# A change to a kernel

A Trainium2 kernel in raw Bass. Each change is traced through the code before it is run; then its result is given, and at the end why.

## The inputs

From the reference program:

~~~python
D_MODEL = 1024
BATCH = 1
SEQ = 512
DEPTH = 1
DEC_BATCH = 8
DEC_SEQ = 1
PAST_LEN = 4096
PAGE_SIZE = 128
A_HEADS = 8
A_HEAD_DIM = 64
A_WIDTH = A_HEADS * A_HEAD_DIM
DECAY_RANK = 64
ICLR_RANK = 64
GATE_RANK = 128
GN_EPS = 64e-5
B_HEADS = 8
B_HEAD_DIM = 64
B_WIDTH = B_HEADS * B_HEAD_DIM
Q_BLOCK = 128
SHIFT_COLS = 3 * A_WIDTH + DECAY_RANK + ICLR_RANK + GATE_RANK
FOX_COLS = 3 * B_WIDTH + B_HEADS
GATE_COLS = 2 * D_MODEL
IN_COLS = SHIFT_COLS + FOX_COLS + GATE_COLS
A_SPLITS = [A_WIDTH, 2 * A_WIDTH, 3 * A_WIDTH, 3 * A_WIDTH + DECAY_RANK, 3 * A_WIDTH + DECAY_RANK + ICLR_RANK]
PEER_HEADS = 8
PEER_N_KEYS = 128
PEER_N_EXPERTS = PEER_N_KEYS * PEER_N_KEYS
PEER_TOPK = 16
PEER_QDIM = 256
PEER_HALF = PEER_QDIM // 2
PEER_BLOCK = 128
DN_ALPHA = (2.0 * DEPTH) ** 0.25
DN_BETA = (8.0 * DEPTH) ** -0.25
LN_EPS = 1e-5
kernel_name = 'rwkv7_fox_peer_hybrid_step'
~~~

The reference program's inputs, by name, type and shape:

~~~text
x_prompt: float32 [1, 512, 1024]
x_sample: float32 [8, 1, 1024]
cache_k: float32 [1, 320, 128, 8, 64]
cache_v: float32 [1, 320, 128, 8, 64]
cache_logf: float32 [1, 320, 128, 8]
state_wkv: float32 [1, 8, 8, 64, 64]
state_shift: float32 [1, 8, 1792]
page_table: int32 [8, 32]
c_prompt: float32 [1, 1024]
c_sample: float32 [8, 1024]
w_ada: float32 [1, 1024, 6144]
b_ada: float32 [1, 6144]
w_in: float32 [1, 1024, 5384]
mu_shift: float32 [1, 1792]
w0: float32 [1, 512]
w2_decay: float32 [1, 64, 512]
a0: float32 [1, 512]
a2_iclr: float32 [1, 64, 512]
g2_gate: float32 [1, 128, 512]
k_k: float32 [1, 512]
k_a: float32 [1, 512]
r_k: float32 [1, 8, 64]
ln_x_w: float32 [1, 512]
ln_x_b: float32 [1, 512]
b_forget: float32 [1, 8]
w_up_a: float32 [1, 512, 1024]
w_up_b: float32 [1, 512, 1024]
w_o: float32 [1, 1024, 1024]
ln1_g: float32 [1, 1024]
ln1_b: float32 [1, 1024]
peer_wq: float32 [1, 1024, 2048]
peer_keys1: float32 [1, 128, 128]
peer_keys2: float32 [1, 128, 128]
peer_u: float32 [1, 16384, 1024]
peer_v: float32 [1, 16384, 1024]
ln2_g: float32 [1, 1024]
ln2_b: float32 [1, 1024]
~~~

## The kernel

This version passes the check below. Parts that the changes do not touch are left out, as marked.

~~~python
from contextlib import ExitStack
import numpy as np
import concourse.bass as bass
from concourse import mybir
P = 128
D = 1024
KD = D // P
T = 512
NT = T // P
NS = 8
TT = T + NS
H = 8
# ... lines 13 to 15 left out
SHIFT = 3 * W + 64 + 64 + 128
MS = SHIFT // P
# ... lines 18 to 23 left out
RING = 8
# ... lines 25 to 28 left out
PH = 8
KEYS = 128
TOP = 16
SLOTS = PH * TOP
# ... lines 33 to 39 left out
CONST = {}
# ... lines 41 to 46 left out
CONST_COLS = _at
CONST_B = CONST["causal"][0]
CONST_C = CONST["headones"][0]
PAR = {}
# ... lines 51 to 53 left out
    PAR[_name] = (_at, _n)
    _at += _n
PAR_ROWS = _at
# ... lines 57 to 60 left out
        at, n = CONST[name]
# ... lines 62 to 82 left out
(LOAD, PROJ, SAMPLE, FOX, PRE, STATE, CHAIN, MIX, OUT, QUERY, PEER) = range(11)
# ... lines 84 to 86 left out
        at, moved = 0, True
# ... lines 88 to 95 left out
BUFFERS = [
    ("const", CONST_B, LOAD, PEER), ("const_b", CONST_C - CONST_B, LOAD, FOX),
    ("const_c", CONST_COLS - CONST_C, PRE, MIX), ("par", PAR_ROWS + 24, LOAD, MIX), ("c_t", KD * 9, LOAD, OUT),
    ("stats", 16, LOAD, PEER), ("eps", 2, LOAD, PEER),
# ... lines 100 to 106 stand in the diff
    ("q_t", NC * T, PROJ, FOX), ("k_t", NC * T, PROJ, FOX), ("v_rows", NT * W, PROJ, FOX),
    ("k_rows", W, PROJ, SAMPLE), ("f", TT, PROJ, FOX), ("f2", TT, PROJ, FOX), ("logf_out", NT * H, PROJ, SAMPLE),
    ("qs", W, PROJ, SAMPLE), ("ks", W, PROJ, SAMPLE), ("vs", W, PROJ, CHAIN), ("bf", 16, LOAD, PROJ),
    ("qb", NS * W, PROJ, SAMPLE), ("pages", RING * W, PROJ, CHAIN), ("scores", H * 256, PROJ, CHAIN),
    ("bias", H * 256, LOAD, SAMPLE), ("small", 649, SAMPLE, CHAIN),
    ("probs", 2 * T, FOX, FOX), ("probs_t", 2 * T, FOX, FOX), ("rowstat", 3 * NT * H, FOX, FOX),
    ("b_out", NC * TT, FOX, MIX),
    ("lora", 512 * 2, LOAD, PRE),
# ... lines 115 to 117 left out
    ("wkv", 2048, STATE, STATE), ("wkv_tmp", 2048, STATE, STATE), ("gate", NC * TT, PRE, MIX), ("lam", NC * NCH, PRE, CHAIN),
# ... lines 119 to 127 left out
    ("h2_t", KD * TT, OUT, QUERY), ("key_t", 2 * P, OUT, PEER), ("key_rows", 2 * P, OUT, OUT),
    ("qp", 16 * TT, QUERY, PEER), ("ta", 2048, QUERY, PEER), ("tb", 2048, QUERY, PEER),
    ("idx", 5 * SLOTS, QUERY, PEER), ("coef", 5 * SLOTS, QUERY, PEER), ("top", 1552, QUERY, PEER),
    ("rows", RING * D, PEER, PEER), ("diag", RING * P, PEER, PEER), ("stage", 4 * RING, PEER, PEER),
    ("ids_row", NS * PAGES, LOAD, CHAIN), ("ids_col", 2, LOAD, LOAD), ("svalue", 32, STATE, STATE),
    ("so_col", 32, STATE, STATE), ("idx_f", SLOTS, QUERY, PEER), ("idx_s", NS, PEER, PEER),
    ("coef_s", NS * NS, PEER, PEER), ("zero", P, PEER, PEER), ("gelu", 288, PEER, PEER),
]
def psum_jobs():
    jobs = []
    def ring(*names):
# ... lines 139 to 147 stand in the diff
    fixed(7, "zs")
    ring(*[f"shift{u}" for u in range(4)], *[f"krows{t}" for t in range(NT)], "logf")
    ring("s_new", "max_t", "max_b", "sum_b")
    for i in range(NT * H + 2):
        if i < NT * H:
            ring(f"qk{i}")
        if 1 <= i <= NT * H:
            ring(f"pt{i - 1}")
# ... lines 156 to 162 left out
    for gp in range(NG):
# ... lines 164 to 171 left out
        for lv in range(LEVELS):
            ring(f"iy{gp}_{lv}", *([f"inv{gp}_{lv}"] if lv < LEVELS - 1 else []), f"invt{gp}_{lv}")
        for n in (2 * gp, 2 * gp + 1):
            ring(f"r{n}", f"u{n}", f"oc{n}", f"st{n}")
    ring("state", f"vt{NG - 1}")
    ring(*[f"mean{c}" for c in range(NC)], "mean_s", *[f"var{c}" for c in range(NC)], "var_s")
    for br in "AB":
        fixed(6, f"gs{br}")
        fixed(7, f"us{br}")
        ring(*[f"{x}{br}{m}" for m in range(KD) for x in ("g", "u")])
    ring("keys", *[f"{x}{j}" for j in range(8) for x in ("an", "ab")])
# ... lines 183 to 190 stand in the diff
        fixed(7, f"y{t}_1")
    ring("tg", *[f"hb{b}_{u}" for b in range(NS) for u in range(2)])
    fixed(6, "ys_0")
    fixed(7, "ys_1")
    place, used, r = {}, [0] * 8, 0
    for name, bank in jobs:
# ... lines 197 to 201 left out
def hybrid_step(nc, x_prompt, x_sample, cache_k, cache_v, cache_logf, state_wkv, state_shift, page_table,
# ... lines 203 to 214 left out
    ds = bass.ds
# ... lines 216 to 219 left out
    with ctx:
# ... lines 221 to 223 left out
        def sem(name):
            return ctx.enter_context(nc.semaphore(name))
        def buf(name):
            at, n, _, _ = PLACE[name]
            return arena[:, at:at + n]
        def const(name):
# ... lines 230 to 236 left out
        par = buf("par")[:, 0:PAR_ROWS]
        par_more = buf("par")[:, PAR_ROWS:PAR_ROWS + 24]
        one_minus_mu, one_minus_ka = par_more[:, 0:MS], par_more[:, MS:MS + NC]
        def param(name, a=0, b=None):
            at, n = PAR[name]
            return par[:, at + a:at + (n if b is None else b)]
        def blocks(name, n):
            return buf(name).rearrange("p (n x) -> p n x", n=n)
        h_t = blocks("h_t", KD)
        c_t = blocks("c_t", KD)
        ada_t = blocks("ada_t", 16)
# ... lines 248 to 273 left out
        key_t, qp = blocks("key_t", 2), blocks("qp", 16)
        idx_u, idx_f, idx_s = buf("idx").bitcast(U32), buf("idx_f"), buf("idx_s").bitcast(U32)
        coef, coef_cols = blocks("coef", 5), buf("coef")
        coef_s, zero, gelu, eps = blocks("coef_s", NS), buf("zero"), buf("gelu"), buf("eps")
        gathered, diag = blocks("rows", RING), blocks("diag", RING)
        bank_full = [sem(f"bank_full{i}") for i in range(8)]
        bank_free = [sem(f"bank_free{i}") for i in range(8)]
        phase_end = sem("phase_end")
        vector_step, scalar_step, pool_step = sem("vector_step"), sem("scalar_step"), sem("pool_step")
        consts_in, x_in, c_in, par_in, shift_in = sem("consts_in"), sem("x_in"), sem("c_in"), sem("par_in"), sem("shift_in")
        ids_in, forget_in, logf_in = sem("ids_in"), sem("forget_in"), sem("logf_in")
        w_in_slot = [sem("w_in_slot0"), sem("w_in_slot1")]
        wf_in, lora_in = sem("wf_in"), sem("lora_in")
        w_used = [sem("w_used0"), sem("w_used1")]
        silu_ready, ada_ready, prefix_ready, tot_ready = sem("silu_ready"), sem("ada_ready"), sem("prefix_ready"), sem("tot_ready")
        prev_ready = sem("prev_ready")
# ... lines 290 to 292 left out
        page_loaded = [sem(f"page_loaded{j}") for j in range(RING)]
        page_free = [sem(f"page_free{j}") for j in range(RING)]
# ... lines 295 to 324 left out
        zero_ready = sem("zero_ready")
# ... lines 326 to 344 left out
        dots_kept = sem("dots_kept")
        row_in = [sem(f"row_in{j}") for j in range(RING)]
        row_free = [sem(f"row_free{j}") for j in range(RING)]
        diag_made = [sem(f"diag_made{j}") for j in range(RING)]
# ... lines 349 to 375 left out
        def full(e, job):
            bank, n = JOB[job]
            e.wait_ge(bank_full[bank], n + 1)
        def read(e, job):
            bank, n = JOB[job]
            e.wait_ge(bank_free[bank], n + 1)
        def bank(job):
            return bank_of[JOB[job][0]]
        def make_link(e, step):
            count = [0]
            def link(ins, job=None, signal=None, at=None):
                if job is not None:
                    ins.then_inc(bank_free[JOB[job][0]], 1)
                    e.wait_ge(bank_free[JOB[job][0]], JOB[job][1] + 1)
                elif signal is not None:
                    ins.then_inc(signal, 1)
                    e.wait_ge(signal, at)
                else:
                    count[0] += 1
                    ins.then_inc(step, 1)
                    e.wait_ge(step, count[0])
            def in_loop(i, turns, per):
                first, k = count[0], [0]
                count[0] += turns * per
                def link_in_loop(ins, wait=True):
                    k[0] += 1
                    assert k[0] <= per
                    ins.then_inc(step, 1)
                    if wait:
                        e.wait_ge(step, i * per + (first + k[0]))
                return link_in_loop
            link.in_loop = in_loop
            return link
        def end_phase(e, phase):
            e.drain().then_inc(phase_end, 1)
            e.wait_ge(phase_end, 3 * (phase + 1))
# ... lines 412 to 414 left out
        last_use = {**{f"ada{j}": f"ada{j}" for j in range(4)}, "q": "q3", "k": "k3", "v": "v3",
# ... lines 416 to 418 left out
                    **{f"wq{j}": f"pq{4 * j + 3}" for j in range(4)}}
        @block.sync
        def _(sp):
            def load(dst, src, signal):
                sp.dma_start(dst, src).then_inc(signal, 16)
# ... lines 424 to 426 left out
            def weights(*names):
                for name in names:
                    i = WJOB[name]
                    if i >= 2:
# ... lines 431 to 448 stand in the diff
            load(buf("bf")[0:8, 0:1], b_forget.rearrange("l h -> h l"), forget_in)
            load(buf("bf")[0:8, 8:16], b_forget.to_broadcast([8, H]), forget_in)
            load(buf("w_f").rearrange("p (k n) -> p k n", k=KD), win[:, :, FCOL:FCOL + H], wf_in)
            load(buf("lora")[0:64, 0:512], w2_decay.rearrange("l r n -> (l r) n"), lora_in)
            load(buf("lora")[64:128, 0:512], a2_iclr.rearrange("l r n -> (l r) n"), lora_in)
            load(buf("lora")[:, 512:1024], g2_gate.rearrange("l r n -> (l r) n"), lora_in)
            weights("ada2", "ada3", "q", "k", "v", "z0", "z1", "z2", "z3", "A0", "A1")
            for u in range(4):
                read(sp, f"shift{u}")
                n = min(4, MS - 4 * u) * P
# ... lines 459 to 461 left out
                sp.sem_inc(shift_stored, 1)
            nk = new_k_prompt.rearrange("l o (t p) h d -> p (l o t) (h d)", p=P)
            nv = new_v_prompt.rearrange("l o (t p) h d -> p (l o t) (h d)", p=P)
            for t in range(NT):
                read(sp, f"krows{t}")
                store(nk[:, t, :], buf("k_rows"))
                sp.wait_ge(stored, OUTPUTS[0])
                sp.sem_inc(krows_out, 1)
            store(nv, v_rows)
            read(sp, "logf")
            store(new_logf_prompt.rearrange("l o (t p) h -> p (l o t) h", p=P),
                  buf("logf_out").rearrange("p (t h) -> p t h", t=NT))
            store(new_k_sample.rearrange("l b o h d -> (l b o) (h d)"), buf("ks")[0:8, :])
            store(new_v_sample.rearrange("l b o h d -> (l b o) (h d)"), buf("vs")[0:8, :])
            store(new_logf_sample.rearrange("l b o h -> (l b o) h"), f[0:8, T:TT])
            sp.wait_ge(stored, OUTPUTS[0])
            sp.sem_inc(proj_stored, 1)
            sp.wait_ge(phase_end, 3 * (FOX + 1))
            load(buf("const_c"), consts[:, CONST_C:CONST_COLS], consts_in)
            sp.wait_ge(phase_end, 3 * (PRE + 1))
            load(buf("wkv"), state_wkv.rearrange("l b h (e i) j -> (l b h e) (i j)", e=2), state_in)
            for i in range(6):
                read(sp, f"svec{i}")
            load(scratch.rearrange("k b w -> b k w"), buf("snat")[0:8, :].rearrange("b (k w) -> b k w", k=6), heads_out)
            sp.wait_ge(heads_out, 16)
            heads = scratch.rearrange("k b (h n) -> (b h) k n", h=H)
            for e in range(2):
                load(buf("shead")[e:P:2, :].rearrange("p (k n) -> p k n", k=6), heads, heads_in)
            load(buf("svalue"), scratch[4, :, :].rearrange("b (h e n) -> (b h e) n", h=H, e=2), heads_in)
# ... lines 491 to 493 left out
            load(scratch_o.rearrange("b (h e n) -> (b h e) n", h=H, e=2), buf("so_col"), heads_out)
# ... lines 495 to 497 left out
            sp.sem_inc(wkv_stored, 1)
# ... lines 499 to 502 left out
            sp.sem_inc(wkv_stored, 1)
            weights("A2", "A3", "B0", "B1", "B2", "B3", "an0", "an1")
            sp.wait_ge(phase_end, 3 * (MIX + 1))
# ... lines 506 to 521 left out
        def _(pool):
# ... lines 523 to 527 left out
            pool.wait_ge(phase_end, 3 * (LOAD + 1))
            ids = buf("ids_row")[0:1, :].bitcast(I32)
            for past, cache in enumerate((cache_k, cache_v)):
                rows_of = cache.rearrange("l n s h d -> (l n) s (h d)")
                with pool.Fori(0, NS) as b:
                    with pool.Fori(0, PAGES // RING) as g:
                        for j in range(RING):
                            page = pool.value_load(ids[:, ds(b * PAGES + g * RING + j, 1)], min_val=0, max_val=POOL - 1)
                            pool.wait_ge(page_free[j], b * 4 + g + (1 + 32 * past))
                            pool.sem_inc(page_seen, 1)
# ... lines 538 to 542 left out
            pool.wait_ge(phase_end, 3 * (QUERY + 1))
            staged = [0]
            def experts(first, passes):
                n = len(passes)
                with pool.Fori(0, SLOTS // TOP) as i:
                    for half in range(2):
                        for k, (t, kind) in enumerate(passes):
                            nc.gpsimd.tensor_copy(
                                stage[:, 2 * RING * half + k:2 * RING * half + k + (RING - 1) * n + 1:n],
                                idx_u[:, ds(i * TOP + (t * SLOTS + half * RING), RING)]).then_inc(stage_ready, 1)
                        pool.wait_ge(stage_ready, i * (2 * n) + (staged[0] + n * (half + 1)))
                        for x in range(RING * n):
                            pool.wait_ge(row_free[x % RING], i * (2 * n) + (first + n * half + x // RING + 2))
                            pool.sem_inc(stage_tick, 1)
                            nc.gpsimd.indirect_dma_start(
                                gathered[:, x % RING, :], None, tables[passes[x % n][1]][:, :],
                                OFF(ap=stage[:, 2 * RING * half + x:2 * RING * half + x + 1], axis=0))\
                                .then_inc(row_in[x % RING], 16)
# ... lines 561 to 568 left out
            for kind in range(2):
                use = TURN[NT] + kind
                for b in range(NS):
                    pool.wait_ge(row_free[b], use + 2)
# ... lines 573 to 575 left out
        def _(pe):
            mm = nc.tensor.matmul
            def begin(job):
                b, n = JOB[job]
                if n:
                    pe.wait_ge(bank_free[b], n)
                return bank_of[b]
            def end(ins, job):
                ins.then_inc(bank_full[JOB[job][0]], 1)
            def weight(name, k, n, at=0):
                i = WJOB[name]
                pe.wait_ge(w_in_slot[i % 2], arrivals(i))
                return slot(i, at, k, n)
            def product(out, pairs, **more):
                for i, (a, b) in enumerate(pairs):
                    ins = mm(out, a, b, start=i == 0, stop=i == len(pairs) - 1, **more)
                return ins
            def turn(out, in_):
# ... lines 594 to 618 stand in the diff
                    o = begin(f"x{t}_{u}")
                    for k in range(4):
                        at = t * D + (4 * u + k) * P
                        ins = turn(o[:, P * k:P * (k + 1)], buf("x_rows")[:, at:at + P])
                    end(ins, f"x{t}_{u}")
            o = begin("xs")
# ... lines 625 to 630 stand in the diff
            for u in range(4):
                o = begin(f"bias{u}")
                for i in range(4):
                    at = (4 * u + i) * P
                    ins = turn(o[:, P * i:P * (i + 1)], buf("prefix")[:, at:at + P])
                end(ins, f"bias{u}")
            end_phase(pe, LOAD)
            hs = [h_t[:, k, T:TT] for k in range(KD)]
            hp = [h_t[:, k, 0:T] for k in range(KD)]
            def rows_s(job, w):
                end(product(begin(job)[0:8, 0:w.shape[2]], [(hs[k], w[:, k, :]) for k in range(KD)]), job)
# ... lines 642 to 729 left out
            for i in (0, 2):
                w, x = kinds[i]
                for c in range(NC):
                    at = (NC * i + c) * NS
                    ins = mm(o[:, at:at + NS], w[:, P * c:P * (c + 1)], x[:, T:TT], start=True, stop=True)
# ... lines 735 to 737 left out
            for c in range(NC):
                ins = mm(o[:, NS * c:NS * (c + 1)], w[:, P * c:P * (c + 1)], x[:, T:TT], start=True, stop=True)
            end(ins, "iclr_s")
            for name, (w, x) in zip(("dec", "iclr", "gate"), kinds):
                for c in range(NC):
                    end(mm(begin(f"{name}{c}")[:, :], w[:, P * c:P * (c + 1)], x[:, 0:T], start=True, stop=True), f"{name}{c}")
            pe.wait_ge(consts_in, 48)
            def head_sums(name, src):
                for c in range(NC):
                    end(mm(begin(f"{name}{c}")[:, :], const("headones"), src[:, c, 0:T], start=True, stop=True), f"{name}{c}")
                end(mm(begin(f"{name}_s")[:, 0:NC * NS], const("headones"), src[:, :, T:TT], start=True, stop=True), f"{name}_s")
            pe.wait_ge(squares_ready, 1)
            head_sums("norm", t1)
            pe.wait_ge(rk_product, 1)
            head_sums("bonus", buf("bk")[:, 0:NC * TT].rearrange("p (c t) -> p c t", c=NC))
            end_phase(pe, PRE)
            for i in range(6):
                o = begin(f"svec{i}")
                for c in range(NC):
                    ins = turn(o[0:8, P * c:P * (c + 1)], svec[:, i, c, :])
                end(ins, f"svec{i}")
            end_phase(pe, STATE)
# ... lines 760 to 774 left out
            def page_values(gp, point, points):
                for k in range(2 * PAGES * point // points, 2 * PAGES * (point + 1) // points):
# ... lines 777 to 783 left out
                    pe.wait_ge(page_loaded[j], 16 * (32 + 4 * n + pg // RING + 1))
# ... lines 785 to 896 left out
            for u in range(2):
                w = weight(f"wo{u}", KD, 512)
                for t in range(NT + 1):
                    a, n = (P * t, P) if t < NT else (T, NS)
                    end(product(begin(f"wo{u}_{t}")[0:n, :], [(mixed[:, k, a:a + n], w[:, k, :]) for k in range(KD)]),
                        f"wo{u}_{t}")
            for t in range(NT):
                pe.wait_ge(h2_ready, t + 1)
                for u in range(2):
                    o = begin(f"h2{t}_{u}")
                    for k in range(4):
                        ins = turn(o[:, P * k:P * (k + 1)], h2[:, t, P * (4 * u + k):P * (4 * u + k + 1)])
                    end(ins, f"h2{t}_{u}")
            pe.wait_ge(h2_ready, NT + 1)
            o = begin("h2s")
            for k in range(KD):
# ... lines 913 to 935 stand in the diff
                    key_scores(t + 3)
                acc = [begin(f"y{t}_{u}") for u in range(2)]
                pe.wait_ge(zero_ready, 1)
                for u in range(2):
                    mm(acc[u][:, :], zero, bc[:, 0, 0:512], start=True, stop=False, skip_group_check=True)
                n = 2 if t < NT - 1 else 1
                with pe.Fori(0, SLOTS // TOP) as i:
                    for x in range(TOP):
                        j, d = (n * x + n - 1) % RING, x % RING
                        pe.wait_ge(row_in[j], i * (32 * n) + 16 * (TURN[t] + n * x // RING + 1))
                        pe.wait_ge(diag_made[d], i * 2 + (16 * t + x // RING + 1))
# ... lines 947 to 949 left out
                        ins.then_inc(row_free[j], 1)
# ... lines 951 to 962 left out
            for b in range(NS):
                pe.wait_ge(row_in[b], 16 * (TURN[NT] + 2))
                for u in range(2):
                    ins = mm(acc[u][0:8, :], coef_s[:, b, :], gathered[:, b, 512 * u:512 * (u + 1)],
# ... lines 967 to 970 left out
        def _(act):
            link = make_link(act, scalar_step)
            fn = nc.scalar.activation
            def take(job, out, src, func=ACT.Copy, last=True, **more):
                full(act, job)
# ... lines 976 to 991 stand in the diff
                take(f"bias{u}", bias[:, h:h + 4, P * t:P * (t + 1)],
                     bank(f"bias{u}")[:, :].rearrange("p (h s) -> p h s", h=4))
            end_phase(act, LOAD)
            take("qs", buf("qs")[0:8, :], bank("qs")[0:8, :])
            for c in range(NC):
                take(f"q{c}", q_t[:, c, :], bank(f"q{c}")[:, :], scale=SCALE)
            for b in range(NS):
                take(f"qb{b}", qb[:, b, :], bank(f"qb{b}")[:, :], scale=SCALE)
# ... lines 1000 to 1052 left out
            for c in range(NC):
                take("lora_s", sig[:, c, T:TT], lo[:, NS * c:NS * (c + 1)], ACT.Sigmoid, last=False,
                     bias=param("w0", c, c + 1))
            for c in range(NC):
                take("iclr_s", iclr[:, c, T:TT], bank("iclr_s")[:, NS * c:NS * (c + 1)], ACT.Sigmoid, last=c == NC - 1,
                     bias=param("a0", c, c + 1))
# ... lines 1059 to 1125 left out
            take("keys", buf("key_t"), bank("keys")[:, 0:2 * P])
            for j in range(8):
                take(f"ab{j}", bc[:, j // 2, 512 * (j % 2):512 * (j % 2 + 1)], bank(f"ab{j}")[:, :])
            def root(n, count):
                act.wait_ge(var_ready, count)
                link(fn(stats[0:n, 14:15], stats[0:n, 13:14], ACT.Sqrt, bias=eps[0:n, 0:1]), signal=root_ready, at=count)
            for t in range(NT + 1):
                root(P if t < NT else NS, t + 1)
            for t in range(NT):
                for u in range(2):
                    take(f"h2{t}_{u}", h2_t[:, 4 * u:4 * u + 4, P * t:P * (t + 1)],
# ... lines 1137 to 1151 stand in the diff
                n = P if t < NT else NS
                act.wait_ge(gate_ready, t + 1)
                link(fn(coef[0:n, t, :], coef[0:n, t, :], ACT.Exp), signal=gate_exps, at=t + 1)
# ... lines 1155 to 1163 stand in the diff
            for t in range(NT):
                if t + 3 < NT + 1:
                    key_scores(t + 3)
                act.wait_ge(coef_ready, t + 1)
                n = 2 if t < NT - 1 else 1
                if n == 1:
                    for j in range(1, RING, 2):
                        act.wait_ge(row_free[j], TURN[t] + 2)
                with act.Fori(0, SLOTS // TOP) as i:
                    for x in range(TOP):
                        j, d = (n * x + n - 1) % RING, x % RING
                        act.wait_ge(row_free[j], i * (2 * n) + (TURN[t] + n * x // RING - n + 3))
# ... lines 1176 to 1185 left out
        def _(dve):
            link = make_link(dve, vector_step)
            tt, ts, stt = nc.vector.tensor_tensor, nc.vector.tensor_scalar, nc.vector.scalar_tensor_tensor
            red = nc.vector.tensor_reduce
            MUL, ADD, SUB, MAX, MIN = ALU.mult, ALU.add, ALU.subtract, ALU.max, ALU.min
            def along(x, shape, *axes):
                for a in axes:
                    x = x.unsqueeze(a)
                return x.to_broadcast(shape)
            link(nc.vector.memset(eps[:, 0:1], LN_EPS))
            link(nc.vector.memset(eps[:, 1:2], GN_EPS))
# ... lines 1197 to 1216 stand in the diff
                for h in range(H):
# ... lines 1218 to 1223 stand in the diff
            end_phase(dve, LOAD)
            for j in range(RING):
                dve.sem_inc(page_free[j], 1)
            read(dve, f"qb{NS - 1}")
            qflat = buf("qb")
            with dve.Fori(0, NS) as b:
                with dve.Fori(0, PAGES // RING) as gg:
                    def page_dot(j):
                        dve.wait_ge(page_loaded[j], b * 64 + gg * 16 + 16)
                        tt(pages[:, j, :], pages[:, j, :], qflat[:, ds(b * W, W)], MUL).then_inc(page_product, 1)
                    def page_sum(j):
                        dve.wait_ge(page_product, b * PAGES + gg * RING + (j + 1))
# ... lines 1236 to 1308 left out
            link(ts(t1[:, :, T:TT], bank("norm_s")[:, 0:NC * NS].rearrange("p (c b) -> p c b", c=NC), 1e-24, None, MAX),
                 job="norm_s")
            read(dve, "gate3")
# ... lines 1312 to 1316 left out
            for c in range(NC):
                link(ts(iclr[:, c, :], iclr[:, c, :], param("k_a", c, c + 1), one_minus_ka[:, c:c + 1], MUL, ADD))
            link(tt(K, K, iclr, MUL))
            rkp = buf("bk")[:, 0:NC * TT].rearrange("p (c t) -> p c t", c=NC)
            link(tt(rkp, R, K, MUL))
            link(tt(rkp, rkp, along(param("r_k"), whole, 2), MUL), signal=rk_product, at=1)
            dve.wait_ge(consts_in, 48)
            for c in range(NC):
                link(nc.vector.tensor_tensor_scan(iclr[:, c, 0:T], const("reset"), sig[:, c, 0:T], 0.0, MUL, ADD))
            link(nc.vector.tensor_copy(iclr[:, :, T:TT], sig[:, :, T:TT]))
            link(tt(sig, iclr, sig, SUB), signal=logs_ready, at=1)
            dve.wait_ge(pre_acts, 2)
            def chunked(x, a=0, b=P):
# ... lines 1330 to 1414 left out
            dve.sem_inc(dev_ready, 1)
# ... lines 1416 to 1468 left out
            for u in range(2):
                for t in range(NT + 1):
                    n = P if t < NT else NS
                    full(dve, f"wo{u}_{t}")
                    part = slice(512 * u, 512 * (u + 1))
                    link(tt(x1[0:n, t, part], bank(f"wo{u}_{t}")[0:n, :], mod(0, t, n)[:, part], MUL), job=f"wo{u}_{t}")
            for t in range(NT + 1):
                n = P if t < NT else NS
                x0 = buf("x2")[:, t * D:(t + 1) * D] if t < NT else buf("xs2")[0:8, :]
                link(stt(x1[0:n, t, :], x0, ALPHA, x1[0:n, t, :], MUL, ADD))
                link(layer_norm(x1[0:n, t, :], n, 0))
# ... lines 1480 to 1490 stand in the diff
            own, spare, cand, grid = (field(256 * k, 256) for k in range(4))
            own, spare = own.rearrange("p (e n) -> p e n", e=2), spare.rearrange("p (e n) -> p e n", e=2)
            t1v = field(1024, 32).rearrange("p (e k) -> p e k", e=2)
            ti = field(1056, 32).bitcast(U32).rearrange("p (e k) -> p e k", e=2)
            tif = field(1088, 32).rearrange("p (e k) -> p e k", e=2)
            cv, cp = field(1120, 16).unsqueeze(1), field(1136, 16).bitcast(U32).unsqueeze(1)
            pos = field(1152, 32).rearrange("p (e k) -> p e k", e=2)
            posf = field(1184, 32).rearrange("p (e k) -> p e k", e=2)
            ssum, smax = field(1216, 8), field(1224, 8)
            def top16(link, values, indices, src, spare):
# ... lines 1501 to 1505 left out
                         lambda i: nc.vector.max_index(indices[:, i, 8:16], values[:, i, 8:16], spare[:, i, :]))
                for step in steps:
                    dve.sem_inc(sort_tick, 1)
# ... lines 1509 to 1516 stand in the diff
                g4 = grid.rearrange("p (x i) -> p x i", i=TOP)
                link(tt(cand.rearrange("p (i j) -> p i j", i=TOP), along(t1v[:, 0, :], square, 2),
                        along(t1v[:, 1, :], square, 1), ADD))
                top16(link, cv, cp, cand.unsqueeze(1), grid.unsqueeze(1))
                link(ts(pos[:, 0, :].bitcast(U32), cp[:, 0, :], 4, None, ALU.logical_shift_right))
                link(ts(pos[:, 1, :].bitcast(U32), cp[:, 0, :], TOP - 1, None, ALU.bitwise_and))
                link(nc.vector.tensor_copy(tif, ti))
                link(nc.vector.tensor_copy(posf, pos.bitcast(U32)))
                for e in range(2):
# ... lines 1526 to 1534 stand in the diff
                link(nc.vector.tensor_copy(smax[0:n], gate_t[:, :, 0]), signal=top_done, at=t + 1)
                link(tt(gate_t, gate_t, along(smax[0:n], [n, PH, TOP], 2), SUB), signal=gate_ready, at=t + 1)
                dve.wait_ge(gate_exps, t + 1)
                link(red(ssum[0:n], gate_t, AX.X, ADD))
# ... lines 1539 to 1544 stand in the diff
                link(tt(y, y, x, MUL), signal=gelu_arg, at=count)
                dve.wait_ge(gelu_tanh, count)
                link(stt(y, y, 1.0, x, ADD, MUL))
                return lambda out: stt(out, y, 0.5, gate_x, MUL, MUL)
            def output(t, n):
                for u in range(2):
                    part = slice(512 * u, 512 * (u + 1))
                    job = f"y{t}_{u}" if t < NT else f"ys_{u}"
                    full(dve, job)
# ... lines 1554 to 1558 left out
            def first_pass(t, chosen):
# ... lines 1560 to 1562 left out
                with dve.Fori(0, SLOTS // TOP) as i:
                    for x in range(TOP):
                        j = n * x % RING
                        dve.wait_ge(row_in[j], i * (32 * n) + 16 * (first + n * x // RING + 1))
                        if x == 0:
                            dve.wait_ge(dots_kept, i + (PH * t + 1))
                        nc.vector.tensor_tensor_reduce(
                            out=gathered[:, j, :], in0=gathered[:, j, :], in1=h2[:, t, :], scale=1.0, scalar=0.0,
                            op0=MUL, op1=ADD, accum_out=dot[:, x:x + 1]).then_inc(row_free[j], 1)
                    for j in range(0, RING, n):
                        dve.wait_ge(row_free[j], i * (2 * n) + (first + 2 * n + 2))
                    nc.vector.tensor_copy(gelu[:, ds(i * TOP + SLOTS, TOP)], dot).then_inc(dots_kept, 1)
                    choose_head(link.in_loop(i, PH, CHOOSE), chosen, i)
                dve.wait_ge(dots_kept, PH * (t + 1) + 1)
# ... lines 1577 to 1586 stand in the diff
                    first_pass(t + 1, t + 2)
                else:
                    full(dve, "tg")
# ... lines 1590 to 1592 left out
            for b in range(NS):
                dve.wait_ge(row_in[b], 16 * (TURN[NT] + 1))
                for u in range(2):
                    full(dve, f"hb{b}_{u}")
# ... lines 1597 to 1601 left out
                dve.sem_inc(row_free[b], 1)
# ... lines 1603 to 1633 left out
~~~

## The check

Each version is built for the chip and then run in the instruction-level simulator with its race detector on. The run must end, and the outputs must be finite and agree with the reference within bounds. A version can fail by a data race, a semaphore race, a deadlock, NaN or inf, wrong values, a read of memory that it has not written, or a refusal by the build. The simulator fills memory that was never written with NaN and refuses most reads of bytes that still belong to an earlier tile.

## Change 1, to the kernel above

~~~diff
--- before.py
+++ after.py
@@ -100,7 +100,7 @@
     ("x_rows", NT * D, LOAD, LOAD), ("xs_rows", D, LOAD, LOAD), ("c_rows", 2 * D, LOAD, LOAD),
     ("par_rows", P, LOAD, LOAD), ("shift_rows", SHIFT, LOAD, LOAD), ("shift_t", MS * NS, LOAD, PROJ),
     ("logf_rows", 2 * D, LOAD, LOAD), ("prefix", 2 * D, LOAD, LOAD), ("page_tot", 64, LOAD, LOAD),
-    ("ada_t", 16 * 9, LOAD, PROJ), ("h_t", KD * TT, LOAD, MIX), ("w_f", KD * H, LOAD, PROJ),
+    ("ada_t", 16 * 9, LOAD, PROJ), ("ada_rows", 2 * 512, LOAD, LOAD), ("h_t", KD * TT, LOAD, MIX), ("w_f", KD * H, LOAD, PROJ),
     ("wring0", 4096, LOAD, QUERY), ("wring1", 4096, LOAD, QUERY),
     ("mix", MS * TT, PROJ, MIX), ("prev", MS * TT, PROJ, PROJ), ("z9", MS * 9, PROJ, PROJ),
     ("shift_out", 512, PROJ, SAMPLE),
@@ -139,9 +139,8 @@
         jobs.extend((n, None) for n in names)
     def fixed(bank, name):
         jobs.append((name, bank))
-    ring("par", "c_t", "shift_t")
-    ring(*[f"ada{j}" for j in range(4)])
-    ring(*[f"x{t}_{u}" for t in range(NT) for u in range(2)], "xs", "suffix", *[f"bias{u}" for u in range(4)])
+    ring("c_t", "ada0", "par", "ada1", "adat0", "ada2", "adat1", "ada3", "adat2", "adat3")
+    ring(*[f"x{t}_{u}" for t in range(NT) for u in range(2)], "xs", "shift_t", "suffix", *[f"bias{u}" for u in range(4)])
     ring("qs", *[f"q{c}" for c in range(NC)], *[f"qb{b}" for b in range(NS)])
     ring("ks", *[f"k{c}" for c in range(NC)], "vs", *[f"v{t}" for t in range(NT)], "f", "fs")
     ring(*[f"z{m}" for m in range(MS)])
@@ -183,8 +182,11 @@
     ring(*[f"wo{u}_{t}" for u in range(2) for t in range(NT + 1)])
     ring(*[f"h2{t}_{u}" for t in range(NT) for u in range(2)], "h2s")
     fixed(7, "pqs")
-    ring(*[f"pq{m}" for m in range(16)])
-    for t in range(NT + 1):
+    for m in range(16):
+        ring(f"pq{m}")
+        if m in (4, 8, 12, 15):
+            ring(f"s0_{(m - 1) // 4}")
+    for t in range(1, NT + 1):
         ring(*[f"s{t}_{g}" for g in range(4)])
     for t in range(NT):
         fixed(6, f"y{t}_0")
@@ -431,18 +433,19 @@
                         full(sp, last_use[WEIGHTS[i - 2][0]])
                     for src, at, n in WEIGHTS[i][1]:
                         load(slot(i, at, src.shape[1], n), src, w_in_slot[i % 2])
-            load(buf("const"), consts[:, 0:CONST_B], consts_in)
-            load(buf("const_b"), consts[:, CONST_B:CONST_C], consts_in)
             load(buf("c_rows")[0:8, 0:D], c_sample[:, :], c_in)
             load(buf("c_rows")[8:9, 0:D], c_prompt[:, :], c_in)
             load(buf("ids_col").bitcast(I32), page_table.rearrange("(t b) g -> (b g) t", t=2), ids_in)
             load(buf("ids_row")[0:1, :].bitcast(I32), page_table.rearrange("(o b) g -> o (b g)", o=1), ids_in)
+            load(buf("const"), consts[:, 0:CONST_B], consts_in)
+            weights("ada0")
+            load(buf("const_b"), consts[:, CONST_B:CONST_C], consts_in)
             for name, src in (("mu_shift", mu_shift), ("w0", w0), ("a0", a0), ("k_k", k_k), ("k_a", k_a),
                               ("r_k", r_k.rearrange("l h n -> l (h n)")), ("ln_x_w", ln_x_w), ("ln_x_b", ln_x_b),
                               ("b_ada", b_ada[:, 0:2 * D])):
                 at, n = PAR[name]
                 load(buf("par_rows")[at:at + n, :], src.rearrange("l (m p) -> (l m) p", p=P), par_in)
-            weights("ada0", "ada1")
+            weights("ada1")
             load(buf("x_rows").rearrange("p (t d) -> p t d", t=NT), x_prompt.rearrange("o (t p) d -> p (o t) d", p=P), x_in)
             load(buf("xs_rows")[0:8, :], x_sample.rearrange("b o d -> b (o d)"), x_in)
             load(buf("shift_rows")[0:8, :], state_shift.rearrange("l b n -> (l b) n"), shift_in)
@@ -594,25 +597,28 @@
                 n = in_.shape[0]
                 at = in_.start_partition if isinstance(in_.start_partition, int) else in_.start_partition()
                 return nc.tensor.transpose(out, in_, ident[at:at + n, at:at + n])
-            pe.wait_ge(consts_in, 32)
-            pe.wait_ge(par_in, 16 * len(PAR))
-            end(turn(begin("par")[:, 0:PAR_ROWS], buf("par_rows")[0:PAR_ROWS, :]), "par")
+            pe.wait_ge(consts_in, 16)
             pe.wait_ge(silu_ready, 1)
             o = begin("c_t")
             for k in range(KD):
                 ins = turn(o[:, 9 * k:9 * k + 9], buf("c_rows")[0:9, P * k:P * (k + 1)])
             end(ins, "c_t")
-            pe.wait_ge(shift_in, 16)
-            o = begin("shift_t")
-            for m in range(MS):
-                ins = turn(o[:, NS * m:NS * (m + 1)], buf("shift_rows")[0:8, P * m:P * (m + 1)])
-            end(ins, "shift_t")
             read(pe, "c_t")
+            def turn_ada(j):
+                read(pe, f"ada{j}")
+                o = begin(f"adat{j}")
+                for m in range(4):
+                    ins = turn(o[:, 9 * m:9 * m + 9], buf("ada_rows")[0:9, 512 * (j % 2) + P * m:512 * (j % 2) + P * (m + 1)])
+                end(ins, f"adat{j}")
             for j in range(4):
-                o, w = begin(f"ada{j}"), weight(f"ada{j}", KD, 512)
-                for m in range(4):
-                    ins = product(o[:, 9 * m:9 * m + 9], [(w[:, k, P * m:P * (m + 1)], c_t[:, k, :]) for k in range(KD)])
-                end(ins, f"ada{j}")
+                w = weight(f"ada{j}", KD, 512)
+                end(product(begin(f"ada{j}")[0:9, :], [(c_t[:, k, :], w[:, k, :]) for k in range(KD)]), f"ada{j}")
+                if j:
+                    turn_ada(j - 1)
+                else:
+                    pe.wait_ge(par_in, 16 * len(PAR))
+                    end(turn(begin("par")[:, 0:PAR_ROWS], buf("par_rows")[0:PAR_ROWS, :]), "par")
+            turn_ada(3)
             pe.wait_ge(x_in, 32)
             for t in range(NT):
                 for u in range(2):
@@ -625,6 +631,12 @@
             for k in range(KD):
                 ins = turn(o[:, NS * k:NS * (k + 1)], buf("xs_rows")[0:8, P * k:P * (k + 1)])
             end(ins, "xs")
+            pe.wait_ge(shift_in, 16)
+            o = begin("shift_t")
+            for m in range(MS):
+                ins = turn(o[:, NS * m:NS * (m + 1)], buf("shift_rows")[0:8, P * m:P * (m + 1)])
+            end(ins, "shift_t")
+            pe.wait_ge(consts_in, 32)
             pe.wait_ge(prefix_ready, 1)
             end(product(begin("suffix")[:, 0:16], [(const("suffix"), buf("page_tot")[:, 0:16])]), "suffix")
             pe.wait_ge(tot_ready, 1)
@@ -913,23 +925,27 @@
                 ins = turn(o[:, NS * k:NS * (k + 1)], h2[0:8, NT, P * k:P * (k + 1)])
             end(ins, "h2s")
             end_phase(pe, OUT)
+            def key_scores(t, groups=range(4)):
+                a, n = (P * t, P) if t < NT else (T, NS)
+                for gg in groups:
+                    o = begin(f"s{t}_{gg}")
+                    for i in range(4):
+                        m = 4 * gg + i
+                        ins = mm(o[0:n, P * i:P * (i + 1)], qp[:, m, a:a + n], key_t[:, m % 2, :], start=True, stop=True)
+                    end(ins, f"s{t}_{gg}")
             pqs = begin("pqs")
             for m in range(16):
                 w = weight(f"wq{m // 4}", KD, 512)
                 a = P * (m % 4)
                 product(pqs[:, NS * m:NS * (m + 1)], [(w[:, k, a:a + P], h2_t[:, k, T:TT]) for k in range(KD)])
                 end(product(begin(f"pq{m}")[:, :], [(w[:, k, a:a + P], h2_t[:, k, 0:T]) for k in range(KD)]), f"pq{m}")
+                if m in (4, 8, 12, 15):
+                    gg = (m - 1) // 4
+                    read(pe, f"pq{4 * gg + 3}")
+                    key_scores(0, [gg])
             pe.drain().then_inc(bank_full[7], 1)
             end_phase(pe, QUERY)
-            def key_scores(t):
-                a, n = (P * t, P) if t < NT else (T, NS)
-                for gg in range(4):
-                    o = begin(f"s{t}_{gg}")
-                    for i in range(4):
-                        m = 4 * gg + i
-                        ins = mm(o[0:n, P * i:P * (i + 1)], qp[:, m, a:a + n], key_t[:, m % 2, :], start=True, stop=True)
-                    end(ins, f"s{t}_{gg}")
-            for t in range(3):
+            for t in (1, 2):
                 key_scores(t)
             for t in range(NT):
                 if t + 3 < NT + 1:
@@ -976,16 +992,19 @@
                 link(fn(out, src, func, **more), job=job if last else None)
             act.wait_ge(c_in, 32)
             link(fn(buf("c_rows")[0:9, D:2 * D], buf("c_rows")[0:9, 0:D], ACT.Sigmoid), signal=c_sigmoid, at=1)
-            take("par", par, bank("par")[:, 0:PAR_ROWS])
             take("c_t", buf("c_t"), bank("c_t")[:, 0:9 * KD])
-            take("shift_t", buf("shift_t"), bank("shift_t")[:, 0:MS * NS])
+            for j in range(4):
+                if j >= 2:
+                    full(act, f"adat{j - 2}")
+                take(f"ada{j}", buf("ada_rows")[0:9, 512 * (j % 2):512 * (j % 2 + 1)], bank(f"ada{j}")[0:9, :])
+                if j == 0:
+                    take("par", par, bank("par")[:, 0:PAR_ROWS])
             act.wait_ge(ada_ready, 1)
             for t in range(NT):
-                for u in range(2):
-                    for k in range(4):
-                        m = 4 * u + k
-                        take(f"x{t}_{u}", h_t[:, m, P * t:P * (t + 1)], bank(f"x{t}_{u}")[:, P * k:P * (k + 1)],
-                             ACT.Identity, last=k == 3, scale=ada_t[:, 8 + m, 8:9], bias=ada_t[:, m, 8:9])
+                for k in range(4):
+                    take(f"x{t}_0", h_t[:, k, P * t:P * (t + 1)], bank(f"x{t}_0")[:, P * k:P * (k + 1)],
+                         ACT.Identity, last=k == 3, scale=ada_t[:, 8 + k, 8:9], bias=ada_t[:, k, 8:9])
+            take("shift_t", buf("shift_t"), bank("shift_t")[:, 0:MS * NS])
             bias = blocks("bias", H)
             for u in range(4):
                 t, h = u // 2, 4 * (u % 2)
@@ -1137,15 +1156,11 @@
                          bank(f"h2{t}_{u}")[:, :].rearrange("p (k x) -> p k x", k=4))
             take("h2s", h2_t[:, :, T:TT], bank("h2s")[:, 0:KD * NS].rearrange("p (k b) -> p k b", k=KD))
             end_phase(act, OUT)
-            for m in range(16):
-                take(f"pq{m}", qp[:, m, 0:T], bank(f"pq{m}")[:, :])
-            take("pqs", qp[:, :, T:TT], bank("pqs")[:, 0:16 * NS].rearrange("p (m b) -> p m b", m=16))
-            end_phase(act, QUERY)
-            def key_scores(t):
+            def key_scores(t, groups=range(4)):
                 n = P if t < NT else NS
                 if t >= 2:
                     act.wait_ge(top_done, t - 1)
-                for gg in range(4):
+                for gg in groups:
                     take(f"s{t}_{gg}", buf("ta" if t % 2 == 0 else "tb")[0:n, 512 * gg:512 * (gg + 1)],
                          bank(f"s{t}_{gg}")[0:n, :])
             def gate_exp(t):
@@ -1155,9 +1170,14 @@
             def gelu_exp(t):
                 act.wait_ge(gelu_arg, t + 1)
                 link(fn(gelu[:, 0:SLOTS], gelu[:, 0:SLOTS], ACT.Tanh, scale=0.7978845608028654), signal=gelu_tanh, at=t + 1)
-            key_scores(0)
+            for m in range(16):
+                take(f"pq{m}", qp[:, m, 0:T], bank(f"pq{m}")[:, :])
+                if m in (4, 8, 12, 15):
+                    key_scores(0, [(m - 1) // 4])
+            take("pqs", qp[:, :, T:TT], bank("pqs")[:, 0:16 * NS].rearrange("p (m b) -> p m b", m=16))
+            gate_exp(0)
+            end_phase(act, QUERY)
             key_scores(1)
-            gate_exp(0)
             key_scores(2)
             gelu_exp(0)
             gate_exp(1)
@@ -1197,20 +1217,8 @@
             dve.wait_ge(c_sigmoid, 1)
             link(tt(buf("c_rows")[0:9, 0:D], buf("c_rows")[0:9, 0:D], buf("c_rows")[0:9, D:2 * D], MUL),
                  signal=silu_ready, at=1)
-            read(dve, "par")
-            link(ts(one_minus_mu, param("mu_shift"), -1.0, 1.0, MUL, ADD))
-            link(ts(one_minus_ka, param("k_a"), -1.0, 1.0, MUL, ADD))
-            for j in range(4):
-                full(dve, f"ada{j}")
-                link(tt(ada_t[:, 4 * j:4 * j + 4, :], bank(f"ada{j}")[:, 0:36].rearrange("p (m b) -> p m b", m=4),
-                        along(param("b_ada", 4 * j, 4 * j + 4), [P, 4, 9], 2), ADD), job=f"ada{j}")
-            link(nc.vector.tensor_scalar_add(ada_t[:, 8:16, :], ada_t[:, 8:16, :], 1.0), signal=ada_ready, at=1)
-            full(dve, "xs")
-            link(tt(h_t[:, :, T:TT], bank("xs")[:, 0:KD * NS].rearrange("p (k b) -> p k b", k=KD), ada_t[:, 8:16, 0:8], MUL),
-                 job="xs")
-            link(tt(h_t[:, :, T:TT], h_t[:, :, T:TT], ada_t[:, 0:8, 0:8], ADD))
             dve.wait_ge(logf_in, 32)
-            dve.wait_ge(consts_in, 32)
+            dve.wait_ge(consts_in, 16)
             prefix = blocks("prefix", 2 * H)
             for t in range(2):
                 past = buf("logf_rows")[:, t * D:(t + 1) * D].rearrange("p (s h) -> p h s", h=H)
@@ -1218,6 +1226,23 @@
                     link(nc.vector.tensor_tensor_scan(prefix[:, t * H + h, :], ones, past[:, h, :], 0.0, MUL, ADD))
             tot = buf("page_tot")
             link(nc.vector.tensor_copy(tot[:, 0:16], prefix[:, :, P - 1]), signal=prefix_ready, at=1)
+            read(dve, "par")
+            link(ts(one_minus_mu, param("mu_shift"), -1.0, 1.0, MUL, ADD))
+            link(ts(one_minus_ka, param("k_a"), -1.0, 1.0, MUL, ADD))
+            for j in range(4):
+                full(dve, f"adat{j}")
+                link(tt(ada_t[:, 4 * j:4 * j + 4, :], bank(f"adat{j}")[:, 0:36].rearrange("p (m b) -> p m b", m=4),
+                        along(param("b_ada", 4 * j, 4 * j + 4), [P, 4, 9], 2), ADD), job=f"adat{j}")
+            link(nc.vector.tensor_scalar_add(ada_t[:, 8:16, :], ada_t[:, 8:16, :], 1.0), signal=ada_ready, at=1)
+            for t in range(NT):
+                full(dve, f"x{t}_1")
+                for k in range(4, KD):
+                    link(ts(h_t[:, k, P * t:P * (t + 1)], bank(f"x{t}_1")[:, P * (k - 4):P * (k - 3)],
+                            ada_t[:, 8 + k, 8:9], ada_t[:, k, 8:9], MUL, ADD), job=f"x{t}_1" if k == KD - 1 else None)
+            full(dve, "xs")
+            link(tt(h_t[:, :, T:TT], bank("xs")[:, 0:KD * NS].rearrange("p (k b) -> p k b", k=KD), ada_t[:, 8:16, 0:8], MUL),
+                 job="xs")
+            link(tt(h_t[:, :, T:TT], h_t[:, :, T:TT], ada_t[:, 0:8, 0:8], ADD))
             full(dve, "suffix")
             link(tt(tot[:, 16:32], bank("suffix")[:, 0:16], tot[:, 0:16], ADD), job="suffix")
             link(tt(prefix, along(tot[:, 16:32], [P, 2 * H, P], 2), prefix, SUB), signal=tot_ready, at=1)
@@ -1480,11 +1505,6 @@
                 link(tt(h2[0:n, t, :], x1[0:n, t, :], mod(2, t, n), MUL))
                 link(tt(h2[0:n, t, :], h2[0:n, t, :], mod(1, t, n), ADD), signal=h2_ready, at=t + 1)
             end_phase(dve, OUT)
-            end_phase(dve, QUERY)
-            for j in range(RING):
-                dve.sem_inc(row_free[j], 2)
-            dve.sem_inc(dots_kept, 1)
-            link(nc.vector.memset(zero, 0.0), signal=zero_ready, at=1)
             top = buf("top")
             def field(at, n):
                 return top[:, at:at + n]
@@ -1509,8 +1529,8 @@
                     for i in rows:
                         link(step(i), wait=i == rows[-1])
             CHOOSE = 30
-            def choose_head(link, t, i):
-                link(nc.vector.tensor_copy(own, buf("ta" if t % 2 == 0 else "tb")[:, ds(i * 256, 256)]
+            def choose_head(link, t, i, head=0):
+                link(nc.vector.tensor_copy(own, buf("ta" if t % 2 == 0 else "tb")[:, ds(i * 256 + head * 256, 256)]
                                            .rearrange("p (e n) -> p e n", e=2)))
                 top16(link, t1v, ti, own, spare)
                 square = [P, TOP, TOP]
@@ -1526,9 +1546,10 @@
                     link(tt(g4, along(posf[:, e, :], square, 2), along(iota, square, 1), ALU.is_equal))
                     link(tt(g4, g4, along(tif[:, e, :], square, 1), MUL))
                     link(red(posf[:, e, :], g4, AX.X, ADD))
-                link(stt(idx_f[:, ds(i * TOP, TOP)], posf[:, 0, :], float(KEYS), posf[:, 1, :], MUL, ADD))
-                link(nc.vector.tensor_copy(idx_u[:, ds(i * TOP + t * SLOTS, TOP)], idx_f[:, ds(i * TOP, TOP)]))
-                link(nc.vector.tensor_copy(coef_cols[:, ds(i * TOP + t * SLOTS, TOP)], cv[:, 0, :]))
+                link(stt(idx_f[:, ds(i * TOP + head * TOP, TOP)], posf[:, 0, :], float(KEYS), posf[:, 1, :], MUL, ADD))
+                link(nc.vector.tensor_copy(idx_u[:, ds(i * TOP + (t * SLOTS + head * TOP), TOP)],
+                                           idx_f[:, ds(i * TOP + head * TOP, TOP)]))
+                link(nc.vector.tensor_copy(coef_cols[:, ds(i * TOP + (t * SLOTS + head * TOP), TOP)], cv[:, 0, :]))
             def gates(t):
                 n = P if t < NT else NS
                 gate_t = coef[0:n, t, :].rearrange("p (h k) -> p h k", h=PH)
@@ -1539,6 +1560,16 @@
                 link(nc.vector.reciprocal(ssum[0:n], ssum[0:n]))
                 link(tt(gate_t, gate_t, along(ssum[0:n], [n, PH, TOP], 2), MUL),
                      signal=idx_ready if t < NT else top_s_ready, at=t + 1 if t < NT else 1)
+            for gg in range(4):
+                read(dve, f"s0_{gg}")
+                with dve.Fori(0, 2) as i:
+                    choose_head(link.in_loop(i, 2, CHOOSE), 0, i, 2 * gg)
+            gates(0)
+            for j in range(RING):
+                dve.sem_inc(row_free[j], 2)
+            dve.sem_inc(dots_kept, 1)
+            end_phase(dve, QUERY)
+            link(nc.vector.memset(zero, 0.0), signal=zero_ready, at=1)
             def gelu_times_gate(x, y, gate_x, count):
                 link(tt(y, x, x, MUL))
                 link(ts(y, y, 0.044715, 1.0, MUL, ADD))
@@ -1577,10 +1608,6 @@
                 done = gelu_times_gate(gelu[:, SLOTS:2 * SLOTS], gelu[:, 0:SLOTS], coef[:, t, :], t + 1)
                 link(done(coef[:, t, :]), signal=coef_ready, at=t + 1)
                 gates(chosen)
-            read(dve, "s0_3")
-            with dve.Fori(0, PH) as i:
-                choose_head(link.in_loop(i, PH, CHOOSE), 0, i)
-            gates(0)
             first_pass(0, 1)
             for t in range(NT):
                 if t < NT - 1:
~~~

### Trace

**Step 1. The diff, hunk by hunk.**
- BUFFERS: adds `("ada_rows", 2 * 512, LOAD, LOAD)`, 4 KiB per partition during LOAD.
- psum_jobs, LOAD: new ring order with `adat0..3`; `par` and `shift_t` move.
- psum_jobs, QUERY: `s0_0..3` are interleaved with `pq{m}`; later scores start at t = 1.
- sync loads: c and ids loads come first, then `const`, `ada0`, `const_b`, then the parameters and `ada1`.
- PE, LOAD: first wait is `consts_in` 16; ada products become [9, 512] rows, turned back by `turn_ada`; `shift_t` moves after `xs`; `consts_in` 32 moves before `suffix`.
- PE, QUERY: `key_scores(0, [gg])` runs inside the pq loop.
- ACT, LOAD: copies ada rows out, takes only `x{t}_0`, takes `shift_t` later.
- ACT, QUERY: group scores and `gate_exp(0)` come before the phase end.
- DVE, LOAD: prefix scans come first, behind `consts_in` 16; DVE takes `adat{j}` and `x{t}_1`.
- DVE, QUERY: tile 0's choosing and `gates(0)` move into QUERY; `choose_head` gains `head`.

**Step 2. Do the PE order and the job order agree in LOAD?** The jobs are c_t, ada0, par, ada1, adat0, ada2, adat1, ada3, adat2, adat3. The PE loop gives c_t; j=0: ada0, par; j=1: ada1, adat0; j=2: ada2, adat1; j=3: ada3, adat2; then `turn_ada(3)`. They agree. After that x0_0 to x3_1, xs, shift_t, suffix and bias agree too. The rule that picks ring banks is left out, but counts follow this order whichever bank is chosen.

**Step 3. Can the ada exchange hang or overwrite a half?** ACT takes ada0 into half 0, then par, then ada1 into half 1, then does `full(act, "adat0")` before ada2 overwrites half 0. PE reaches adat0 after `read(pe, "ada0")`, which needs only ACT's first copy. At the last trip ACT waits for adat1 before writing ada3 into half 1, and PE issued adat1 before ada3. No cycle appears. The count on adat0 sits on the last of its four transposes, and the Trainium skill's TensorE page states that matmuls complete in program order, so the half has been read.

**Step 4. Shapes of the new operands.** `c_t[:, k, :]` is [128, 9] stationary and `w[:, k, :]` is [128, 512] moving, so the output is [9, 512] fp32, exactly one 2 KiB bank. Each transpose takes [9, 128] to [128, 9]; four fill columns 0 to 35, which DVE reads. DVE's `ts` on `x{t}_1` has one PSUM tensor input and two fp32 [P, 1] scalars from SBUF. It covers k = 4..7 while ACT covers k = 0..3, so the `h_t` writes are disjoint.

**Step 5. The changed first wait on the constants.** The old lines issued both constant loads and then waited `pe.wait_ge(consts_in, 32)`, the total. The new sync lines are `load(buf("const"), ..., consts_in)`, `weights("ada0")`, `load(buf("const_b"), ..., consts_in)`. Each load adds 16 to the one semaphore. PE now waits `consts_in` 16 and then transposes with `ident`; DVE waits 16 before its scans.

Does something keep the second load from being issued until the first has landed? Between them stands only `weights("ada0")`. Its guard is `if i >= 2`, and ada0 is the first weight name issued on this queue, so no printed wait applies to it; it only issues loads on `w_in_slot`. No `sp.wait_ge(consts_in, 16)` appears. Both loads are therefore in flight together on the sync queue.

Does one queue order them? The Trainium skill's DMA page says completion is not FIFO per issuing engine, and that with two DMAs in flight on one semaphore a wait for the first's count can pass on the second's early engine completions before the first has landed. For example, 10 increments from `const` plus 6 from `const_b` meet 16 while six engines' shares of `const` are missing. So this wait can be met by different increments, and it guards the identity that the `c_t` turn reads.

**Step 6. Does another line cover it by accident?** PE's next wait is `silu_ready` 1, which DVE raises after `c_sigmoid`, hence after `c_in` 32. Those c loads were issued earlier and say nothing of `const`. DVE's `logf_in` 32 comes from gathers behind `ids_in`, again unrelated. The full wait `consts_in` 32 stands only after `shift_t`. Nothing orders `const` before the first transpose except the ambiguous 16.

**Step 7. The other shared semaphores, for contrast.** `c_in` waits 32 for two loads, `x_in` 32 for two, `par_in` `16 * len(PAR)`, and `consts_in` 48 comes after `const_c`, which is issued only after the FOX phase end. All are totals. The new 16 is the only partial printed wait with a second load in flight.

**Step 8. The rest of LOAD on DVE.** The prefix scans precede `read(dve, "par")`; PE's par turn needs `par_in` and `consts_in`, neither from DVE. `prefix_ready` is raised before `suffix` needs it. ACT's x{t}_0 takes wait `ada_ready`, raised after adat3, before any x job is needed from DVE. No hang. `ones` is defined in a left-out line.

**Step 9. QUERY order.** Jobs: pq0..pq4, s0_0, pq5..8, s0_1, pq9..12, s0_2, pq13..15, s0_3. PE's `if m in (4, 8, 12, 15)` gives the same. At m=4 it reads pq3, so qp 0..3 are written; at m=15 it reads pq15 itself, which ACT takes before the score group. ACT waits on s0_3 after pq15, then pqs, raised by the PE drain. No cycle.

**Step 10. DVE in QUERY.** Group gg covers `ta` columns 512·gg, heads 2gg and 2gg+1: `i * 256 + head * 256` with i = 0, 1. For gg = 3 this ends at 2048, the size of `ta`. `in_loop(i, 2, CHOOSE)` adds 60 per group, and the wait is `i * 30 + first + k`. `top`, `idx`, `coef` and `idx_f` live from QUERY. `gates(0)` waits `gate_exps` 1, supplied by ACT before its phase end, and raises `top_done` 1, which later lets `key_scores(2)` through. `zero`, a PEER buffer, is still cleared after the phase end.

**Step 11. Weighing.** The job orders, the ada halves and the QUERY pipeline close on printed lines. The one fault is at the first PE wait: `consts_in` 16 with two unordered 16-increments in flight, a semaphore race that would also expose `ident` to an unfinished load. It is the first thing met in LOAD. A checker that took loads on one queue as landing in order would let it through, which leaves some chance of a pass; the forecast is a semaphore race.

Verdict before the run: it fails with a semaphore race (chance of passing: 24 in 100).

### Result

The version failed with a semaphore race.

~~~text
SemaphoreRace: PE (I-1580) waits for semaphore $120 consts_in >= 16, which can be met by SP (I-56) (incremented it to 16) and also by SP (I-58) (incremented it to 32): on hardware the wait may pass after either.
~~~

## Trying a fix

Steps 5 and 6 found this fault. PE's first wait, I-1580 at `consts_in` 16, can be met by the `const` load (I-56, to 16) or the `const_b` load (I-58, to 32), since nothing makes SP hold I-58 back; DVE's wait for 16 is exposed likewise.

~~~diff
--- before.py
+++ after.py
@@ -440,5 +440,4 @@
             load(buf("const"), consts[:, 0:CONST_B], consts_in)
             weights("ada0")
-            load(buf("const_b"), consts[:, CONST_B:CONST_C], consts_in)
             for name, src in (("mu_shift", mu_shift), ("w0", w0), ("a0", a0), ("k_k", k_k), ("k_a", k_a),
                               ("r_k", r_k.rearrange("l h n -> l (h n)")), ("ln_x_w", ln_x_w), ("ln_x_b", ln_x_b),
@@ -447,4 +446,6 @@
                 load(buf("par_rows")[at:at + n, :], src.rearrange("l (m p) -> (l m) p", p=P), par_in)
             weights("ada1")
+            sp.wait_ge(consts_in, 16)
+            load(buf("const_b"), consts[:, CONST_B:CONST_C], consts_in)
             load(buf("x_rows").rearrange("p (t d) -> p t d", t=NT), x_prompt.rearrange("o (t p) d -> p (o t) d", p=P), x_in)
             load(buf("xs_rows")[0:8, :], x_sample.rearrange("b o d -> b (o d)"), x_in)
~~~

SP issues `const_b` only after the 16 increments of `const` have arrived, so they alone can meet the waits of PE and DVE for 16. The totals 32 and 48 stay, and no semaphore or space is added. The wait depends on a load already issued, so it closes no cycle; `const_b` is needed only behind PE's wait for 32. The main risk is a second fault, in the moved LOAD or QUERY work, that the first one hid. Chance of passing: 80 in 100.

The patched version passed the check.

The run confirms that holding `const_b` behind SP's wait for 16 cures the race for PE and DVE alike; it was not run on a chip. Given up is the overlap of the `const` and `const_b` loads, and `x_rows` and the later SP loads now also stand behind that wait. That `const_b` is needed only behind PE's wait for 32 rests partly on left-out lines.

## Why change 1 failed

The deciding rule comes from the message and from the Trainium skill's DMA page: with two DMAs in flight on one semaphore, a wait for the first count can pass on the second's early engine completions. An increment that the wait does not count is safe once it is ordered after the wait, or after the increments that the wait counts; `const_b` was ordered after neither.

In the old kernel PE and DVE waited 32, the total of both loads, so no partial count was tested. A run on a chip could go wrong: `turn` could read an `ident` not fully landed (not run).

The trace in hindsight. Step 5 decided it, and its split of 10 plus 6 increments does sum to 16. Step 6 rightly found no other order through `silu_ready` or `logf_in`. Recounted: 9 columns times 4 is 36, and head 7's slice ends at 7·256 + 256 = 2048, as steps 4 and 10 say. Step 8 is incomplete where it says that PE's par turn needs nothing from DVE: on PE's queue that turn stands behind `pe.wait_ge(silu_ready, 1)`, which DVE raises, but DVE raises it before its scans, so no hang follows. Step 11 places the one fault at PE's wait, although DVE's wait for 16, which step 5 had noted, is open in the same way. The result settles the doubt in step 11 about a checker that takes queue order as landing order: this one does not. The patched version keeps the ada exchange and the QUERY pipeline unaltered, so steps 3 and 9 are borne out in the simulator. Step 2 set aside the left-out bank rule, and step 8 the left-out line of `ones`.

To carry over. When a wait on a DMA semaphore is for less than the total, for example because a change lowered it so as to start earlier, check whether another load on that semaphore can be in flight at that wait. If so, give the early part its own semaphore, or order the other load after the early part's full count or after every wait for that count.
